# A change to a kernel

A Trainium2 kernel in raw Bass. Each change is traced through the code before it is run; then its result is given, and at the end why.

## The inputs

From the reference program:

~~~python
D_MODEL = 1024
BATCH = 1
SEQ = 256
DEPTH = 1
LRU_WIDTH = 1024
LRU_HEADS = 16
LRU_HEAD_DIM = LRU_WIDTH // LRU_HEADS
LRU_CONV = 4
LRU_C = 8.0
HYENA_WIDTH = 1024
HYENA_ORDER = 2
HYENA_CONV = 3
FILTER_EMB = 33
FILTER_BANDS = (FILTER_EMB - 1) // 2
FILTER_HIDDEN = 64
DECAY_FAST = 0.3
DECAY_SLOW = 1.5
DECAY_TARGET = 1e-2
N_BRANCHES = 2
IN_COLS = 2 * LRU_WIDTH + (HYENA_ORDER + 1) * HYENA_WIDTH + N_BRANCHES * D_MODEL
N_EXPERTS = 16
CAPACITY_FACTOR = 2
D_FF_EXPERT = 2 * D_MODEL
EPS = 1e-6
DEPTH_2 = 2
CHUNK = 64
N_MEM = 256
HEAD_DIM = 64
A_HEADS = 6
A_WIDTH = A_HEADS * HEAD_DIM
A_DECAY_LORA = 32
A_ICLR_LORA = 32
A_VRES_LORA = 32
A_GATE_LORA = 64
A_GN_EPS = 64e-5
A_PROJ = 3 * A_WIDTH + A_DECAY_LORA + A_ICLR_LORA + A_GATE_LORA
B_HEADS = 6
B_WIDTH = B_HEADS * HEAD_DIM
B_PREV_CHUNKS = 8
B_BAND = (B_PREV_CHUNKS + 1) * CHUNK
REL_MAX = 256
N_REL = CHUNK - 1 + REL_MAX + 1
C_GROUPS = 4
C_GROUP_DIM = 64
C_WIDTH = C_GROUPS * C_GROUP_DIM
X_HEADS = 4
def setup_inputs(seed=0):
    out = dict(first_inputs(seed))
    for name, value in second_inputs(seed + 1).items():
        if name != "x":
            out[name + "_2"] = value
    return out
def setup_inputs(seed=0):
    import zlib
    import numpy as np
    out = dict(_drawn_inputs(seed))
    spreads = {}
    factors = {'g_mix': 3.905,
     'lru_b_r': 8.0,
     'lru_b_i': 8.0,
     'conv_b_b': 8.0,
     'filt_b1': 5.806,
     'filt_b2': 2.816,
     'filt_freq': 8.0,
     'g_ffn': 3.399,
     'g_final': 4.459,
     'a_k_k_2': 8.0,
     'a_gn_b_2': 6.207,
     'b_q_gain_2': 5.756,
     'b_k_gain_2': 5.164,
     'norm_cross_2': 4.269,
     'norm_mem_2': 2.908,
     'x_q_gain_2': 4.378,
     'x_k_gain_2': 4.433}
    for name, (base, spread) in spreads.items():
        noise = np.random.default_rng([zlib.crc32(name.encode()), seed]).standard_normal(out[name].shape)
        drawn = base * np.exp(spread * noise) if base else spread * noise
        out[name] = __import__('jax').numpy.asarray(drawn.astype(out[name].dtype))
    for name, factor in factors.items():
        out[name] = (out[name] * factor).astype(out[name].dtype)
    return out
~~~

## The kernel

This version passes the check below. Parts that the changes do not touch are left out, as marked.

~~~python
import math
from contextlib import ExitStack
import numpy as np
import concourse.bass as bass
from concourse import mybir
F32 = mybir.dt.float32
F32R = mybir.dt.float32r
ALU = mybir.AluOpType
ACT = mybir.ActivationFunctionType
AXX = mybir.AxisListType.X
P = 128
T = 256
TT = T // P
D = 1024
KD = D // P
# ... lines 16 to 20 left out
EXPERTS, CAP, FE = 16, 32, 2048
# ... lines 22 to 35 left out
    cols, at = {}, 0
# ... lines 37 to 51 left out
    cols, at = {}, 0
# ... lines 53 to 58 left out
def constants():
# ... lines 60 to 96 left out
    tt = np.linspace(0.0, 1.0, T, dtype=f4)[:, None]
# ... lines 98 to 100 left out
    lo, hi = math.log(1e-2) / 1.5, math.log(1e-2) / 0.3
# ... lines 102 to 105 left out
    for part, first, count in (("a_x", 0, 4), ("hy_v", 8, 4), ("hy_x1", 12, 4), ("hy_x2", 16, 4),
                               ("a_gate", 4, 4), ("gates", 20, 8)):
# ... lines 108 to 111 left out
    after = []
# ... lines 113 to 127 left out
class Banks:
    def __init__(self, plan, banks, sems):
        self.banks, self.sems, self.reader, self.count, self.at = banks, sems, [], [], {}
        seen = {"act": 0, "dve": 0, None: 0}
        for g, (key, reader) in enumerate(plan):
# ... lines 133 to 137 left out
    def bank(self, key):
        return self.banks[self.at[key] % 4]
    def was_read(self, eng, key):
        g = self.at[key]
        eng.wait_ge(self.sems[self.reader[g]], self.count[g])
    def claim(self, pe, key):
        g = self.at[key]
        assert g == self.next, (key, g, self.next)
        self.next += 1
        if g >= 4 and self.reader[g - 4]:
            pe.wait_ge(self.sems[self.reader[g - 4]], self.count[g - 4])
        return self.banks[g % 4]
def dense_plan():
    plan = []
    for part, count, reader in (("a_x", 4, "dve"), ("hy_v", 4, "dve"), ("hy_x1", 4, "dve"), ("hy_x2", 4, "dve"),
                                ("a_gate", 4, "act"), ("gates", 8, "act"),
                                ("w_a_out", 4, "dve"), ("w_b_out", 4, "dve"), ("w_o", 4, "dve")):
# ... lines 155 to 167 left out
def small_plan():
    plan = []
    def add(reader, *key):
        plan.append((key, reader))
    add("act", "norm", "g_mix")
# ... lines 173 to 181 left out
    for n in range(2):
        for half in range(2):
            for tt in range(TT):
                for d in range(2):
                    add("dve", "taps", n, half, tt, d)
        for half in range(2):
            for m in range(4):
                add("act", "spec_k", n, half, m)
        for half in range(2):
            for f in range(2):
                for im in range(2):
# ... lines 193 to 204 stand in the diff
    for l in range(LAYERS):
        add("act", "norm", f"norm_ffn1{l}")
        for i in range(4):
            add("dve", "ffn1", l, i)
        add("act", "norm", f"norm_mix{l}")
        for i in range(3):
            add("act", "qk_norm", l, i)
# ... lines 212 to 234 left out
        for tt in range(TT):
# ... lines 236 to 268 left out
def program(nc, A, out):
    ctx = ExitStack()
    with ctx:
        def sb(name, shape, dt=F32):
            return ctx.enter_context(nc.sbuf_tensor(name, shape, dt))
# ... lines 274 to 278 left out
        def S(name):
            if name not in sems:
                sems[name] = ctx.enter_context(nc.semaphore(name))
            return sems[name]
# ... lines 283 to 288 left out
        sq = sb("sq", [P, KD, T])
        rstd = sb("rstd", [P, T])
        tiny = sb("tiny", [P, 64])
# ... lines 292 to 299 left out
        ctx.enter_context(nc.sbuf_tensor("scr_rest", [P, SCR - 2 * KD * T], F32))
        psd = [ctx.enter_context(nc.psum_tensor(f"psd{i}", [P, 512], F32)) for i in range(4)]
        psx = [ctx.enter_context(nc.psum_tensor(f"psx{i}", [P, 512], F32)) for i in range(4)]
        def at(kib, *shape, parts=P):
            n = math.prod(shape)
            v = scr[0:parts, int(kib * 256):int(kib * 256) + n]
            assert kib * 256 + n <= SCR
            names = " ".join("abcd"[:len(shape)])
            return v if len(shape) == 1 else v.rearrange(
                f"p ({names}) -> p {names}", **{k: s for k, s in zip("abcd", shape)})
        def pc(name, i=0, lo=0, hi=P):
            return par[lo:hi, PCOL[name] + i:PCOL[name] + i + 1]
        def cst(name, n):
            return con[:, CCOL[name]:CCOL[name] + n]
        ident, ones, bones = cst("ident", P), cst("ones", P), cst("bones", P)
        eps_col = con[:, CCOL["eps"]:CCOL["eps"] + 1]
        gneps_col = con[:, CCOL["gneps"]:CCOL["gneps"] + 1]
        plan, MOE, after = stream_plan()
        AFTER = MOE + EXPERTS * ESLOTS
        SN = {(k, i): n for n, (k, i, _, _) in enumerate(plan)}
# ... lines 320 to 335 left out
        XB = Banks(small_plan(), psx, x_read)
        def slot_of(key):
            return SN[key if key in SN else (key, key[3])]
        def d_ready(eng, key):
            eng.wait_ge(slots_done, slot_of(key) + 1)
            return DB.bank(key)
        def x_ready(eng, *key):
            eng.wait_ge(x_done, XB.at[key] + 1)
            return XB.bank(key)
# ... lines 345 to 357 left out
        def cut_ahead(cutter, key):
            n = slot_of(key)
            last = max(s for s in dense_slots if (s < MOE) == (n < MOE))
            for l in range(LAYERS):
                if n <= SN[(("mix_in", l), 10)]:
                    last = min(last, SN[(("mix_in", l), 10)])
            cutter.upto(min(dense_slots[min(dense_at[n] + 2, len(dense_slots) - 1)], last))
        def prime(cutter, key):
            cutter.upto(dense_slots[dense_at[slot_of(key)] + 1])
        def m2(bank):
            return bank[:, :].rearrange("p (m t) -> p m t", m=2)
        def tri(bank, n=P):
            return bank[:, 0:HP * n].rearrange("p (q n) -> p q n", q=HP)
        NORMS = ["g_mix", "g_ffn", "g_final"]
        for l in range(LAYERS):
            NORMS += [f"norm_ffn1{l}", f"norm_mix{l}", f"norm_cross{l}", f"norm_ffn2{l}"]
        sq_ready, h_ready = S("sq_ready"), S("h_ready")
        def x_made(eng, part, l, i):
            if part == "g_final":
                eng.wait_ge(h_ready, 4 * NORMS.index(part) + i + 1)
            elif part in ("moe_acc", "ffn1", "ffn2"):
                XB.was_read(eng, (part, i) if l is None else (part, l, i))
            else:
                DB.was_read(eng, (part if l is None else (part, l), i))
# ... lines 382 to 387 left out
        v_tok, x1_tok, x2 = at(32, TT, D), at(40, TT, D), at(48, 8, T)
        bd, lr, li, le, lh = at(56, 4, 8, P), at(72, 8, T), at(80, 8, T), at(88, 8, T), sq
        w3h, decay, taps_s, taps_d = at(56, 2, 2, 512, parts=64), at(64, TT, D), hx_at(0, TT, D), hx_at(8, TT, D)
        spec_k, spec_y = at(72, 4, D), hx_at(0, 4, D)
        fwd, inv = at(0, TT, 2 * T), at(4, 4, T)
        filt_w, zT = rstd, at(72, T, parts=33)
        gated = at(88, 8, T)
        h_tok, onehot = at(0, TT, D), at(8, TT, EXPERTS, CAP)
        weighted, PT, xs = at(12, TT, 4, CAP), at(13, T), at(14, KD, CAP)
        aff, lg, slots = at(15, TT, 16), at(15.25, TT, 16), at(15.5, TT, 16)
# ... lines 398 to 403 stand in the diff
        kv_st, k_sq, k_rs, k_gain = at(26, 512), at(28, 2, T), at(30, T), at(15.75, LAYERS, 2)
        kv = nc.dram_tensor("kv", (LAYERS, 8, P, 512), F32, kind="Internal").ap()
        sg, fa = at(0, 2, 2, T), at(4, 2, 2, T)
        fa_hi, fa_lo = (halves[:, i * 1024:(i + 1) * 1024].rearrange("p (f i t) -> p f i t", f=2, i=2) for i in (2, 3))
        ycat, pb, ts = at(0, 8, T), at(8, NPB, T), at(29, 10, T)
        al, rt, be, kt = at(39, HP, T), at(42, HP, T), at(45, HP, T), at(48, HP, T)
        rs3 = al
        rq = tiny[:, 52:64]
        v_tm, ab, bm, km = hx_at(8, TT, AW), at(85.5, 6, P), at(51, HP, P), at(57, HP, P)
        MATS = {n: [at(63 + 1.5 * (2 * i + p), HP, P) for p in range(2)] for i, n in enumerate(
# ... lines 414 to 419 left out
        yc2, spread = sq[:, 0:2, :].rearrange("p a t -> p (a t)")[:, 0:AW], at(90, 6, 64)
        sqf = sq[:, :, :].rearrange("p a t -> p (a t)")
# ... lines 422 to 429 left out
        mn_hi, mn_lo = (halves[:, i * 2048:(i + 1) * 2048].rearrange("p (k t) -> p k t", k=KD) for i in (0, 1))
        xk, xv, xq = at(64, 8, T), at(80, TT, D), at(32, 8, T)
# ... lines 432 to 435 left out
        squares_of = {g: late_sq for g in NORMS if g.startswith(("norm_ffn", "norm_mix", "norm_cross"))}
        SUMMED = [g for g in NORMS if g in squares_of]
# ... lines 438 to 441 left out
        def _(pe):
            act_halves = (h_hi, h_lo)
            def done(ins):
                ins.then_inc(x_done, 1)
            def cut(n, **kw):
                j = dense_at[n]
                pe.wait_ge(lo_cut, 2 * j + 1)
                name = list(kw)[0]
                return [w[j % 2][:, :].rearrange(f"p ({name} c) -> p {name} c", **kw) for w in (w_hi, w_lo)]
            def rest_cut(n):
                pe.wait_ge(lo_cut, 2 * dense_at[n] + 2)
            def three(o, w, a, start, stop, **kw):
# ... lines 454 to 481 stand in the diff
                by_piece = g is not None or ready is not None
                tiles = [(m, k) for k in range(KD) for m in range(2)] if by_piece else [
                    (m, k) for m in range(2) for k in range(KD)]
                for m, k in tiles:
                    if g is not None and m == 0 and k % 2 == 0:
                        pe.wait_ge(h_ready, 4 * NORMS.index(g) + k // 2 + 1)
                    if ready and m == 0 and k % 2 == 0:
                        pe.wait_ge(S(ready[0]), ready[1] + k // 2 + 1)
                    if m == 0 and k == KD // 2:
                        rest_cut(slot_of(key))
                    c = slice(m * P, (m + 1) * P)
                    first = (m, k) == (0, 0) if by_piece else k == 0
                    mm = three(b[:, m, :], [v[:, k, c] for v in w], [v[:, k, :] for v in rhs],
                               first, k == KD - 1, skip_group_check=by_piece)
                mm.then_inc(slots_done, 1)
            def ffn(which, l):
                for f in range(FSTEPS + 1):
                    if f < FSTEPS:
                        dense((which, l, "gate", f), g=f"norm_{which}{l}" if f == 0 else None)
                        if f == 0:
                            norm(f"norm_{which}{l}")
                        dense((which, l, "up", f))
                    e = f - 1
                    if f:
# ... lines 506 to 510 left out
                        def down(i, dt):
                            c = slice(dt * P, (dt + 1) * P)
                            return three(acc[dt // 2][:, dt % 2, :], [v[:, i, c] for v in w],
                                         [v[:, e % 2, i, :] for v in (fa_hi, fa_lo)],
                                         e == 0 and i == 0 and dt % 2 == 0, e == FSTEPS - 1 and i == 1,
                                         skip_group_check=True)
# ... lines 517 to 583 left out
            for n in range(2):
                pe.wait_ge(S(f"w3_in{n}"), 16)
                for half in range(2):
                    for tt in range(TT):
                        for d in range(2):
                            b = XB.claim(pe, ("taps", n, half, tt, d))
                            done(pe.matmul(b[:, :], sq[0:64, 2, tt * P:(tt + 1) * P], w3h[:, d, half, :],
# ... lines 591 to 619 left out
                            mm = pe.matmul(b[:, :], inv[:, m, tt * P:(tt + 1) * P],
                                           spec_y[:, m, half * 512:(half + 1) * 512], start=(m == 0), stop=(m == 3))
                    else:
                        for c in range(2):
                            for m in range(4):
                                mm = pe.matmul(m2(b)[:, c, :], spec_y[:, m, (2 * i + c) * P:(2 * i + c + 1) * P],
                                               inv[:, m, :], start=(m == 0), stop=(m == 3))
                    done(mm)
# ... lines 628 to 660 stand in the diff
                               skip_group_check=True)
            mm.then_inc(S("x_moved"), 1)
            pe.wait_ge(S("slotT"), 1)
            for tt in range(TT):
                mm = pe.transpose(psd[3][:, tt * 16:tt * 16 + 16], slotT[:, tt * P:(tt + 1) * P], ident[0:16, 0:16])
            mm.then_inc(S("slots_turned"), 1)
            XB.was_read(pe, ("h_tok", 1, 1))
            turn = psd[0][:, :].rearrange("p (b n) -> p b n", b=4)
# ... lines 669 to 672 left out
            def expert(pair, e, keys):
                first = e * ESLOTS
                pe.wait_ge(S("onehot"), 1)
                for k in range(KD):
                    for tt in range(TT):
                        mm = pe.matmul(psd[0][:, k * CAP:(k + 1) * CAP], h_tok[:, tt, k * P:(k + 1) * P],
# ... lines 679 to 682 left out
                for t in range(16):
                    s = first + t
                    landed(pair, s)
                    for j in range(4):
                        mm = pe.matmul(psd[t // 8][32 * j:32 * j + 32, :], xs[:, t % 8, :],
                                       e_ring[s % ERING][:, j * 512:(j + 1) * 512], start=(t % 8 == 0), stop=(t % 8 == 7),
                                       skip_group_check=True)
# ... lines 690 to 694 left out
                for tt in range(TT):
                    mm = pe.transpose(psd[1][:, tt * P:(tt + 1) * P],
# ... lines 697 to 708 left out
                for t in range(0, 8, 2):
                    for q in (t, t + 1):
                        landed(pair, first + 16 + q)
                    for half in range(2):
                        for j in range(4):
                            n, kt_ = first + 16 + t + j // 2, 2 * t + j
                            mm = pe.matmul(psd[2 + half][32 * j:32 * j + 32, :],
                                           actT[:, kt_ % 4, 32 * (kt_ // 4):32 * (kt_ // 4) + 32],
                                           down_rows(n)[:, j % 2, half * 512:(half + 1) * 512], start=(t == 0), stop=(t == 6),
                                           skip_group_check=True)
# ... lines 719 to 739 left out
            for l in range(LAYERS):
# ... lines 741 to 758 left out
                key = (("mix_in", l), 10)
# ... lines 760 to 829 left out
                def turned(tt, names):
                    for x_ in names:
# ... lines 832 to 834 left out
                        elif tt == 0:
                            pe.wait_ge(S("rw_scaled"), 4 * l + "abk".index(x_) + 1)
# ... lines 837 to 848 left out
                def from_state(b, g):
                    DB.was_read(pe, (("state", l), g - 1))
                    c = g % 4
                    for q in range(HP):
                        for p in range(2):
                            mm = pe.matmul(tri(b)[rows[p], q, c * CH:(c + 1) * CH], Xs[rows[p], g - 1, q, :],
                                           RT[rows[p], q, c * CH:(c + 1) * CH], start=False, stop=(c == 3),
                                           skip_group_check=True)
# ... lines 857 to 876 left out
                def mix_out_part(i, ks, flag, first=False, last=False):
                    key = (("mix_out", l), i)
# ... lines 879 to 1077 left out
        def _(act):
            def read(ins):
                ins.then_inc(x_read["act"], 1)
            def copy(o, i):
                return act.activation(o, i, ACT.Copy)
            def cut_weights(j, n, half):
# ... lines 1084 to 1087 left out
                act.activation(w_hi[j % 2][:, c], ring[n % RING][:, c], ACT.Copy).then_inc(hi_cut, 1)
            cutter = Cutter(act, cut_weights)
            pieces = [0]
            def cut_act(src, hi, ready=None):
# ... lines 1092 to 1096 left out
                copy(hi, src).then_inc(S("act_hi_cut"), 1)
            ffn_pieces = [0]
            def cut_acts(src, hi, pieces_=range(4), mid=None):
                for i in pieces_:
                    two = slice(2 * i, 2 * i + 2)
# ... lines 1102 to 1104 left out
            def norm(g, part=None, l=None, src=None, hi=h_hi, each=None, between=None, before_cut=None, mid=None):
                q = NORMS.index(g)
                src = x if src is None else src
                if q and part != "g_final":
                    act.wait_ge(h_ready, 4 * q)
                for i in range(4):
                    if each:
                        each(i)
                    if part:
                        x_made(act, part, l, i)
                    act.activation(sq[:, 2 * i:2 * i + 2, :], src[:, 2 * i:2 * i + 2, :],
                                   ACT.Square).then_inc(sq_ready, 1)
                if between:
                    between()
                b = x_ready(act, "norm", g)
                read(act.activation(rstd[:, :], b[:, 0:T], ACT.Sqrt, bias=eps_col, scale=1.0 / D))
                if before_cut:
                    before_cut()
                if hi is not None:
                    cut_acts(h, hi, mid=mid)
            def scaled_hi(g, i, hi):
                pieces[0] += 1
                ffn_pieces[0] += 1
                for k in (2 * i, 2 * i + 1):
                    ins = act.activation(hi[:, k, :], x[:, k, :], ACT.Copy, scale=pc(g, k))
                ins.then_inc(S("act_hi_cut"), 1)
            def late_norm(g, part, l, first, each=None, hi=h_hi):
                for i in range(4):
# ... lines 1133 to 1135 left out
                    two = slice(2 * i, 2 * i + 2)
                    scaled_hi(g, i, hi)
                    act.activation(late_sq[:, two, :], x[:, two, :], ACT.Square).then_inc(sq_ready, 1)
# ... lines 1139 to 1156 left out
            act.activation(tiny[:, 16:32], tiny[:, 0:16], ACT.Exp, scale=-1.0).then_inc(S("lam_exp"), 1)
# ... lines 1158 to 1166 left out
            def lru(d, first, second):
                if d:
                    act.wait_ge(S("lru_scan"), 1)
                for kind, (dst, bias) in enumerate(((lr, "lru_b_r"), (li, "lru_b_i"))):
                    for i in range(4):
                        b = m2(x_ready(act, "lru", d, kind, i))
                        for m in range(2):
                            c = 2 * i + m
                            ins = act.activation(dst[:, c, :], b[:, m, :], ACT.Sigmoid, bias=pc(bias, 8 * d + c))
                        read(ins)
                act.drain()
                for c in range(KD):
                    act.activation(le[:, c, :], lr[:, c, :], ACT.Exp, scale=tiny[:, 48 + 8 * d + c:49 + 8 * d + c])
                cut_ahead(cutter, first)
                act.drain()
                for c in range(KD):
                    act.activation(lr[:, c, :], lr[:, c, :], ACT.Exp, scale=tiny[:, 32 + 8 * d + c:33 + 8 * d + c])
                act.drain().then_inc(S("lru_exp"), 1)
                cut_ahead(cutter, second)
                act.wait_ge(S("lru_neg"), d + 1)
                act.activation(le[:, :, :], le[:, :, :], ACT.Sqrt, bias=1.0).then_inc(S("lru_mult"), 1)
            def gates(i):
                if i < 7:
                    cut_ahead(cutter, ("gates", i))
# ... lines 1191 to 1193 left out
            for i in range(4):
                cut_ahead(cutter, ("a_gate", i))
# ... lines 1196 to 1203 left out
            cut_ahead(cutter, ("gates", 7))
            for i in range(2):
                cut_ahead(cutter, ("w_a_out", 2 * i))
                act.wait_ge(S("filt_red"), i + 1)
                act.activation(sq[0:64, 1 + i, :], sq[0:64, 1 + i, :], ACT.Sin).then_inc(S("filt_sin"), 1)
            cut_ahead(cutter, ("w_a_out", 3))
            for tt in (0, 1):
                act.activation(decay[:, tt, :], decay[:, 1, :], ACT.Exp,
                               scale=con[:, CCOL["negt"] + tt:CCOL["negt"] + tt + 1])
                act.drain()
            act.drain().then_inc(S("decay"), 1)
            for n in range(2):
                for half in range(2):
                    for m in range(4):
                        b = x_ready(act, "spec_k", n, half, m)
                        read(copy(spec_k[:, m, half * 512:(half + 1) * 512], b[:, :]))
            cut_acts(x2, h_hi)
# ... lines 1221 to 1237 stand in the diff
                    act.wait_ge(slots_done, PAIR * pair + first + 8)
                    act.activation(sg_e, psd[0][:, :], ACT.Silu).then_inc(S("sg_e"), 1)
                    act.wait_ge(S("turned"), 2 * pair + e + 1)
                    copy(actT[:, :, :], psd[0][:, :].rearrange("p (b n) -> p b n", b=4)).then_inc(S("actT"), 1)
                    act.wait_ge(S("kv_made"), 2 * pair + e + 1)
                    if keys:
                        act.activation(k_sq, m2(psd[0]), ACT.Square).then_inc(S("k_squared"), 1)
                    act.wait_ge(S("kv_stage_free"), 32 * pair + 16 * e + 16)
                    copy(kv_st, psd[0][:, :]).then_inc(S("kv_read"), 1)
                    act.wait_ge(slots_done, PAIR * pair + first + ESLOTS)
                    copy(ye[:, 0, :], psd[2][:, :]).then_inc(S("ye_ready"), 1)
                    if keys:
                        act.wait_ge(S("k_summed"), 2 * pair + e + 1)
                        act.activation(k_rs, psd[1][:, 0:T], ACT.Sqrt, bias=eps_col,
                                       scale=1.0 / 256).then_inc(S("k_root"), 1)
# ... lines 1253 to 1261 left out
            norm("g_final", "moe_acc", hi=None)
            for l in range(LAYERS):
# ... lines 1264 to 1272 left out
                for i in range(11):
                    cut_ahead(cutter, (("mix_in", l), i))
                    if 5 <= i < 8:
                        DB.was_read(act, (("mix_in", l), i))
                        act.activation(sq[:, 2 * i - 10:2 * i - 8, :], pb[:, 2 * i:2 * i + 2, :],
                                       ACT.Square).then_inc(S("qk_sq"), 1)
                    if i == 8:
                        b = x_ready(act, "qk_norm", l, 0)
                        read(act.activation(rq, b[:, 0:12], ACT.Sqrt, bias=eps_col, scale=1.0 / 64))
                        for n in range(2):
                            b = m2(x_ready(act, "qk_norm", l, 1 + n))
                            read(act.activation(rs3[:, 2 * n:2 + n, :], b[:, 0:2 - n, :], ACT.Sqrt, bias=eps_col,
                                                scale=1.0 / 64))
# ... lines 1286 to 1288 left out
                for hd in range(6):
                    act.wait_ge(S("score_max"), 6 * l + hd + 1)
                    for it, (lo_, hi_) in enumerate(((0, P), (P, AW))):
                        act.activation(prob[:, hd, lo_:hi_], prob[:, hd, lo_:hi_], ACT.Exp,
                                       bias=tiny[:, 2 * hd + it:2 * hd + it + 1],
                                       accum_out=tiny[:, 12 + 2 * hd + it:13 + 2 * hd + it])
# ... lines 1295 to 1302 left out
                for m in range(2):
                    ins = act.activation(ycat[:, 6 + m, :], b[:, m, :], ACT.Copy, scale=pc(f"c_pool_scale{l}", m))
                read(ins)
                act.wait_ge(S("kk_raw"), l + 1)
                act.activation(sq[:, 0:3, :], kk, ACT.Square).then_inc(S("kk_sq"), 1)
# ... lines 1308 to 1312 left out
                for kind, (dst, bias) in enumerate(((rt, "a_w0"), (aa, "a_a0"), (gg, None))):
                    for i in range(2):
                        b = m2(x_ready(act, "lora", l, kind, i))
                        for m in range(2 if i == 0 else 1):
                            j = 2 * i + m
                            ins = copy(dst[:, j, :], b[:, m, :]) if bias is None else act.activation(
                                dst[:, j, :], b[:, m, :], ACT.Sigmoid, bias=pc(f"{bias}{l}", j))
                        read(ins)
                if l:
                    b = x_ready(act, "vdown", l)
                    read(copy(vtmp, b[0:32, 0:T]))
                    for i in range(2):
                        b = m2(x_ready(act, "vup", l, i))
                        for m in range(2 if i == 0 else 1):
                            j = 2 * i + m
                            ins = act.activation(yy[:, j, :], b[:, m, :], ACT.Sigmoid, bias=pc("a_v0", j))
# ... lines 1329 to 1331 left out
                act.activation(e3, be[:, :, :], ACT.Exp, scale=-rate).then_inc(S("decay_exp"), 1)
                act.activation(e2, kt[:, :, :], ACT.Exp, scale=rate).then_inc(S("decay_exp"), 1)
                act.activation(e1, kt[:, :, :], ACT.Exp, scale=-rate).then_inc(S("decay_exp"), 1)
# ... lines 1335 to 1345 left out
                def gn_square(tt):
                    act.wait_ge(S("y_mean"), 2 * l + tt + 1)
                    act.activation(yc2.rearrange("p (q t) -> p q t", q=HP), yy[:, :, tt * P:(tt + 1) * P],
                                   ACT.Square).then_inc(S("yc_sq"), 1)
                def gn_root(tt):
                    b = x_ready(act, "var", l, tt)
                    read(act.activation(tiny[:, 6 * tt:6 * tt + 6], b[:, 0:6], ACT.Sqrt, bias=gneps_col,
                                        scale=1.0 / 64))
                for x_ in "akv":
                    turned(0, x_)
                for tt in range(TT):
                    for name, dst in (("P2", "P2"), ("P2T", "P2T"), ("P4", "P4"), ("P4T", "P4T"), ("P8", "P2"),
# ... lines 1358 to 1369 left out
                        if tt == 0 and name == "P4T":
                            copy(h_hi[:, 3:8, :], ycat[:, 3:8, :]).then_inc(S("mix_rest_hi"), 1)
# ... lines 1372 to 1379 left out
                def mix_hi(tt):
                    tok = slice(tt * P, (tt + 1) * P)
                    act.wait_ge(S("mix_made"), 2 * l + tt + 1)
                    copy(h_hi[:, 0:3, tok], ycat[:, 0:3, tok]).then_inc(S("mix_hi"), 1)
# ... lines 1384 to 1387 left out
                late_norm(f"norm_cross{l}", "mix_out", l, (("x_q", l), 0),
                          each=lambda i: cut_ahead(cutter, (("mix_out", l), i)) if i < 3 else None, hi=mn_hi)
                for i in range(4):
                    cut_ahead(cutter, (("x_q", l), i))
                    DB.was_read(act, (("x_q", l), i))
                    act.activation(sqq[:, 2 * i:2 * i + 2, :], xq[:, 2 * i:2 * i + 2, :],
                                   ACT.Square).then_inc(S("x_sq"), 1)
                b = x_ready(act, "xnorm", l, "q", 0)
                read(act.activation(rq[:, 0:8], b[:, 0:8], ACT.Sqrt, bias=eps_col, scale=1.0 / 256))
                for hd in range(4):
                    act.wait_ge(S("xscore_max"), 4 * l + hd + 1)
                    for it in range(TT):
                        j = 2 * hd + it
                        act.activation(xprob[:, j, :], xprob[:, j, :], ACT.Exp, bias=tiny[:, j:j + 1],
                                       accum_out=tiny[:, 12 + j:13 + j])
# ... lines 1403 to 1407 left out
                late_norm(f"norm_ffn2{l}", "x_o", l, ("ffn2", l, "gate", 0),
                          each=lambda i: cut_ahead(cutter, (("x_o", l), i)) if i < 3 else None)
                ffn("ffn2", l)
        @block.vector
        def _(dve):
            def read(ins):
                ins.then_inc(x_read["dve"], 1)
            def dread(ins):
                ins.then_inc(d_read["dve"], 1)
# ... lines 1417 to 1430 left out
            def low(src, hi, lo, i, flag):
                two = slice(2 * i, 2 * i + 2)
                cut_act(src[:, two, :], hi[:, two, :], lo[:, two, :]).then_inc(S(flag), 1)
            def cut_acts(src, flag=None, pieces_=range(4)):
                dve.drain().then_inc(S("act_made"), len(pieces_))
                for i in pieces_:
                    two = slice(2 * i, 2 * i + 2)
# ... lines 1438 to 1440 left out
            def norm(g, dst=None, src=None, halves_=(h_hi, h_lo), before_cut=None, mid=None):
                src = x if src is None else src
                XB.was_read(dve, ("norm", g))
                dve.reciprocal(rstd[:, :], rstd[:, :])
                dve.drain()
                dst = h if dst is None else dst
                if before_cut:
                    before_cut()
                for i in range(5):
                    if i < 4:
                        for k in (2 * i, 2 * i + 1):
                            ins = dve.scalar_tensor_tensor(out=dst[:, k, :], in0=src[:, k, :], scalar=pc(g, k),
                                                           in1=rstd[:, :], op0=ALU.mult, op1=ALU.mult)
                        ins.then_inc(S("act_made") if halves_ else h_ready, 1)
                    if i and halves_:
                        two = slice(2 * i - 2, 2 * i)
                        cut_act(dst[:, two, :], *(v[:, two, :] for v in halves_)).then_inc(h_ready, 1)
                if mid:
                    mid()
            def scaled_low(g, i, hi, lo):
                pieces[0] += 1
                dve.wait_ge(S("act_hi_cut"), pieces[0])
                for k in (2 * i, 2 * i + 1):
                    ins = dve.scalar_tensor_tensor(out=lo[:, k, :], in0=x[:, k, :], scalar=pc(g, k),
                                                   in1=hi[:, k, :].bitcast(F32), op0=ALU.mult, op1=ALU.subtract)
                ins.then_inc(h_ready, 1)
# ... lines 1467 to 1534 left out
            def conv(b, dst, taps, centre, w, bias):
                b = m2(b)
                order = [centre] + [j for j in range(taps) if j != centre]
                for j in order:
                    o = j - centre
                    for m in range(2):
                        if o == 0:
                            ins = dve.tensor_scalar(dst[m], b[:, m, :], w(j, m), bias(m), ALU.mult, ALU.add)
                        else:
                            a0, a1 = max(0, -o), T - max(0, o)
                            ins = dve.scalar_tensor_tensor(out=dst[m][:, a0:a1], in0=b[:, m, a0 + o:a1 + o],
# ... lines 1546 to 1597 left out
            for i in range(4):
                two = slice(2 * i, 2 * i + 2)
                tt_(le[:, two, :], le[:, two, :], ga[:, two, :], ALU.mult).then_inc(S("act_made"), 1)
# ... lines 1601 to 1630 left out
            for n in range(2):
# ... lines 1632 to 1646 left out
                for half in range(2):
                    XB.was_read(dve, ("spec_k", n, half, 3))
                    cs = slice(half * 512, (half + 1) * 512)
# ... lines 1650 to 1662 left out
                for i in range(4):
                    b = x_ready(dve, "inv", n, i)
                    if n == 0:
                        tt, cs = i % 2, slice((i // 2) * 512, (i // 2 + 1) * 512)
# ... lines 1667 to 1672 left out
            for i in range(4):
                cut_ahead(cutter, ("w_b_out", i))
                b = m2(d_ready(dve, ("w_b_out", i)))
                two = slice(2 * i, 2 * i + 2)
                dread(tt_(sq[:, two, :], b, gs[:, KD + 2 * i:KD + 2 * i + 2, :], ALU.mult))
                dve.drain()
                tt_(gated[:, two, :], gated[:, two, :], sq[:, two, :], ALU.add).then_inc(S("act_made"), 1)
                low(gated, mn_hi, mn_lo, i, "merged")
            for i in range(4):
                cut_ahead(cutter, ("w_o", i))
# ... lines 1683 to 1689 stand in the diff
            read(tt_(lg, b, tiny[:, 4:6].unsqueeze(2).broadcast_to([P, TT, 16]), ALU.subtract))
            dve.drain().then_inc(S("lg_shift"), 1)
            dve.wait_ge(S("aff_exp"), 1)
            dve.reciprocal(tiny[:, 2:4], tiny[:, 0:2])
            dve.drain()
            tt_(aff, aff, tiny[:, 2:4].unsqueeze(2).broadcast_to([P, TT, 16]), ALU.mult)
# ... lines 1696 to 1707 stand in the diff
            dve.tensor_tensor_scan(slotT, ones16, msk, 0.0, ALU.mult, ALU.add)
            dve.drain()
            tt_(slotT, slotT, msk, ALU.mult)
            dve.drain().then_inc(S("slotT"), 1)
            dve.wait_ge(S("slots_turned"), 1)
            dve.tensor_copy(slots, psd[3][:, 0:32].rearrange("p (t e) -> p t e", t=TT))
            dve.drain()
            for tt in range(TT):
                tt_(onehot[:, tt, :, :], cst("iota", CAP).unsqueeze(1).broadcast_to([P, EXPERTS, CAP]),
                    slots[:, tt, :].unsqueeze(2).broadcast_to([P, EXPERTS, CAP]), ALU.is_equal)
            dve.drain().then_inc(S("onehot"), 1)
            XB.was_read(dve, ("norm_mem",))
            dve.reciprocal(rmem, rmem).then_inc(S("mem_root"), 1)
# ... lines 1721 to 1723 left out
            def expert(pair, e, keys):
                first = MOE + e * ESLOTS
                dve.wait_ge(S("xs_made"), 2 * pair + e + 1)
                dve.tensor_copy(xs[:, :, :].rearrange("p k c -> p (k c)"), psd[0][:, 0:T]).then_inc(S("xs_ready"), 1)
                for tt in range(TT):
                    tt_(weighted[:, tt, :, :],
                        onehot[:, tt, bass.ds(2 * pair + e, 1), :].broadcast_to([P, 4, CAP]),
                        aff[:, tt, bass.ds(2 * pair + e, 1)].unsqueeze(2).broadcast_to([P, 4, CAP]), ALU.mult)
# ... lines 1732 to 1734 left out
                tt_(act_e, psd[1][:, :], sg_e, ALU.mult).then_inc(S("act_e"), 1)
                dve.wait_ge(S("PT_made"), 2 * pair + e + 1)
                dve.tensor_copy(PT, psd[1][:, 0:T]).then_inc(S("PT_ready"), 1)
                dve.wait_ge(slots_done, PAIR * pair + first + ESLOTS)
                dve.tensor_copy(ye[:, 1, :], psd[3][:, :]).then_inc(S("ye_ready"), 1)
                if keys:
                    dve.wait_ge(S("k_root"), 2 * pair + e + 1)
                    dve.reciprocal(k_rs, k_rs)
                    dve.drain()
                    dve.wait_ge(S("kv_read"), 2 * pair + e + 1)
                    for m in range(2):
                        c = slice(m * T, (m + 1) * T)
# ... lines 1747 to 1757 left out
            for l in range(LAYERS):
# ... lines 1759 to 1852 left out
                def masked(tt, name, n=64):
                    for p in range(2):
                        b = tri(x_ready(dve, name, l, tt, p), n)
                        for dst, mk in {"A": (("Aoff", "off32"), ("A", "low16")), "AT": (("AT", "up16"),),
                                        "BT": (("BT", "up32"),), "CT": (("CT", "upi32"),),
                                        "DT": (("DT", "upi32"),)}[name]:
                            ins = tt_(MATS[dst][p], b, mask(mk, n), ALU.mult)
# ... lines 1860 to 1893 left out
                def bonus():
                    for i in range(2):
                        b, m = m2(x_ready(dve, "bonus", l, 0, i)), 2 - i
                        two = slice(2 * i, 2 * i + m)
# ... lines 1898 to 1908 left out
                for tt in range(TT):
# ... lines 1910 to 1924 left out
                    if tt == 0:
                        for j in range(HP):
                            ins = dve.scalar_tensor_tensor(out=bonus_in[:, j, :], in0=r_[:, j, :],
                                                           scalar=pc(f"a_r_k{l}", j), in1=k_[:, j, :], op0=ALU.mult,
                                                           op1=ALU.mult)
                        ins.then_inc(S("rk_ready"), 1)
# ... lines 1931 to 1962 left out
                def evict(part, i):
# ... lines 1964 to 1966 left out
                    two = slice(2 * i, 2 * i + 2)
# ... lines 1968 to 2007 left out
        def _(pool):
            def load(dst, src, flag):
                pool.dma_start(dst, src).then_inc(S(flag), 16)
            def sum_squares(g):
                s, q = squares_of.get(g, sq), 4 * NORMS.index(g)
                pool.wait_ge(sq_ready, q + 2)
                pool.tensor_tensor(s[:, 0:2, :], s[:, 0:2, :], s[:, 2:4, :], ALU.add)
                pool.wait_ge(sq_ready, q + 4)
# ... lines 2016 to 2038 left out
            for i in range(4):
                two = mem[:, 2 * i:2 * i + 2, :]
# ... lines 2041 to 2045 left out
            pool.drain().then_inc(S("mem_squared"), 1)
# ... lines 2047 to 2104 left out
        def _(sp):
            def slot(n, src, words=SLOT):
                if n >= RING:
                    sp.wait_ge(lo_cut, 2 * (n - RING + 1))
                sp.dma_start(ring[n % RING][:, 0:words], src).then_inc(land[n % RING], 16)
            sp.dma_start(x[:, :, :], A["xT"].rearrange("(k p) t -> p k t", p=P)).then_inc(S("x_in"), 16)
            sp.dma_start(con[:, :], A["consts"]).then_inc(S("con_in"), 16)
            sp.dma_start(par[:, :], A["params"]).then_inc(S("par_in"), 16)
            for n, (_, _, name, i) in enumerate(plan):
                slot(n, A[name][i])
            def expert_slot(s, pair):
# ... lines 2116 to 2123 left out
                sp.dma_start(dst, src).then_inc(e_land[s % ERING], 16)
            for s in range(ERING):
                if s == ERING_SCR:
                    sp.wait_ge(S("z_cut"), 1)
                elif s == ERING_SCR + 5:
                    sp.wait_ge(S("merged"), 4)
                elif ERING_RING <= s < ERING_RING + RING:
                    sp.wait_ge(lo_cut, 2 * (MOE - RING + s - ERING_RING + 1))
                elif s == ERING_CUT:
                    sp.wait_ge(slots_done, MOE - 1)
                elif s == ERING_CUT + 2:
                    sp.wait_ge(slots_done, MOE)
                expert_slot(s, 0)
# ... lines 2137 to 2142 stand in the diff
                    sp.wait_ge(slots_done, PAIR * pair + (MOE + s - ERING + 1))
                    expert_slot(s, pair)
                    if s == 16 + ERING - 1:
                        sp.wait_ge(S("kv_made"), 2 * pair + 1)
                        kv_slot(1, pair)
                    if s == ESLOTS + 16 + ERING - 1:
                        sp.wait_ge(S("kv_made"), 2 * pair + 2)
                        kv_slot(0, pair + 1)
            for s in range(ERING, PAIR):
                sp.wait_ge(slots_done, PAIR * (EXPERTS // 2 - 1) + MOE + s - ERING + 1)
                expert_slot(s, EXPERTS // 2 - 1)
                if s == 16 + ERING - 1:
                    sp.wait_ge(S("kv_made"), EXPERTS - 1)
                    kv_slot(1, EXPERTS // 2 - 1)
            for m, (_, _, name, (l, i)) in enumerate(after):
                n = AFTER + m
                if m < RING:
                    sp.wait_ge(slots_done, FREE + ERING_RING + m + 1)
                else:
                    sp.wait_ge(lo_cut, 2 * (dense_at[n - RING] + 1))
# ... lines 2163 to 2169 left out
                sp.dma_start(dst, src).then_inc(land[n % RING], 16)
            x_made(sp, "ffn2", LAYERS - 1, 3)
            sp.dma_start(out.rearrange("(k p) t -> p k t", p=P), x[:, :, :]).then_inc(S("out_stored"), 16)
            sp.wait_ge(S("out_stored"), 16)
# ... lines 2174 to 2212 left out
        "w_o": tiles(a["w_o"][0]),
# ... lines 2214 to 2242 left out
~~~

## The check

Each version is built for the chip and then run in the instruction-level simulator with its race detector on. The run must end, and the outputs must be finite and agree with the reference within bounds. A version can fail by a data race, a semaphore race, a deadlock, NaN or inf, wrong values, a read of memory that it has not written, or a refusal by the build. The simulator fills memory that was never written with NaN and refuses most reads of bytes that still belong to an earlier tile. The race detector takes semaphore waits and drains, with what follows from them, as order. Queue order serves between TensorE's matmuls and transposes, except in the row-tile case below; on another engine it does not order a compute instruction's write after an earlier compute instruction's read, whatever the distance. It also counts as data races, when nothing orders them, two engines on one PSUM bank and 32-partition quadrant, reads included; two matmuls from different row tiles of one tiling mode into one bank and quadrant; and two Pool instructions in which different Q7 cores both read or both write the same 16 partitions, the cores being counted from each operand's start partition. A wait on an engine's compute instruction covers its earlier compute instructions. Most reads of SBUF or PSUM bytes last written under another tensor's name are refused, padding included.

## Change 1, to the kernel above

~~~diff
--- before.py
+++ after.py
@@ -193,12 +193,11 @@
                     add("dve", "spec_u", n, half, f, im)
         for i in range(4):
             add("dve", "inv", n, i)
-    add("act", "norm", "g_ffn")
-    add("act", "norm_mem")
     add("dve", "router")
     for tt in range(TT):
         for i in range(2):
             add("act", "h_tok", tt, i)
+    add("act", "norm_mem")
     for i in range(4):
         add("dve", "moe_acc", i)
     add("act", "norm", "g_final")
@@ -398,6 +397,7 @@
         sg_e, act_e, actT, ye = at(16, 512), at(18, 512), at(20, 4, P), at(22, 2, 512)
         wk, msk, slotT, ones16 = (at(26 + i, T, parts=16) for i in range(4))
         top8 = at(30, 8, parts=16)
+        router_sq, token_rs = at(32, KD, T), tiny[:, 6:8]
         wr = v_first[:, 0, 0:KD * EXPERTS].rearrange("p (k e) -> p k e", k=KD)
         mem, mem_sq, rmem = at(40, KD, T), at(22, 2, 2, T), at(31, T)
         mem_n, kv_w = (x, sq), at(32, SLOT)
@@ -454,28 +454,37 @@
                 for i, (u, v) in enumerate(((0, 0), (0, 1), (1, 0))):
                     mm = pe.matmul(o, w[u], a[v], start=start and i == 0, stop=stop and i == 2, **kw)
                 return mm
-            def norm(g, first=0, last=4):
+            def norm(g):
                 q = NORMS.index(g)
-                b = XB.bank(("norm", g)) if first else XB.claim(pe, ("norm", g))
+                b = XB.claim(pe, ("norm", g))
                 if g in SUMMED:
                     pe.wait_ge(squares_summed, SUMMED.index(g) + 1)
                     for k in range(2):
                         mm = pe.matmul(b[:, 0:T], ones, squares_of.get(g, sq)[:, k, :], start=(k == 0), stop=(k == 1))
                     done(mm)
                     return
-                for k in range(2 * first, 2 * last):
+                for k in range(KD):
                     if k % 2 == 0:
                         pe.wait_ge(sq_ready, 4 * q + k // 2 + 1)
-                    mm = pe.matmul(b[:, 0:T], ones, squares_of.get(g, sq)[:, k, :], start=(k == 0), stop=(k == KD - 1),
-                                   skip_group_check=True)
-                if last == 4:
+                    mm = pe.matmul(b[:, 0:T], ones, squares_of.get(g, sq)[:, k, :], start=(k == 0), stop=(k == KD - 1))
+                done(mm)
+            def route(i):
+                q = NORMS.index("g_ffn")
+                b = XB.bank(("router",)) if i else XB.claim(pe, ("router",))
+                pe.wait_ge(sq_ready, 4 * q + i + 1)
+                for k in (2 * i, 2 * i + 1):
+                    for tt in range(TT):
+                        mm = pe.matmul(b[:, 32 + tt:33 + tt], router_sq[:, k, tt * P:(tt + 1) * P], ones[:, 0:1],
+                                       start=(k + tt == 0), stop=(k == KD - 1), skip_group_check=True)
+                if i == 3:
+                    mm.then_inc(S("token_squares"), 1)
+                pe.wait_ge(h_ready, 4 * q + i + 1)
+                for k in (2 * i, 2 * i + 1):
+                    for tt in range(TT):
+                        mm = pe.matmul(b[:, tt * 16:tt * 16 + 16], h[:, k, tt * P:(tt + 1) * P], wr[:, k, :],
+                                       start=False, stop=(k == KD - 1), skip_group_check=True)
+                if i == 3:
                     done(mm)
-            def then_norm(key, g, ready, rhs=act_halves):
-                for i in range(4):
-                    dense((key, i), rhs, ready=None if i else ready)
-                    if i > 1:
-                        norm(g, i - 2, i - 1)
-                norm(g, 2)
             def dense(key, rhs=act_halves, g=None, ready=None):
                 b = m2(DB.claim(pe, key))
                 w = cut(slot_of(key), k=KD)
@@ -628,33 +637,32 @@
             pe.wait_ge(S("z_cut"), 1)
             for i in range(4):
                 dense(("w_b_out", i))
-            then_norm("w_o", "g_ffn", ("merged", 0), (mn_hi, mn_lo))
-            b = XB.claim(pe, ("norm_mem",))
-            pe.wait_ge(S("mem_squared"), 1)
-            for i in range(2):
-                mm = pe.matmul(b[:, 0:T], ones, mem_sq[:, 0, i, :], start=(i == 0), stop=(i == 1))
-            done(mm)
-            b = XB.claim(pe, ("router",))
             pe.wait_ge(S("wr_in"), 16)
-            for tt in range(TT):
-                for k in range(KD):
-                    if tt == 0 and k % 2 == 0:
-                        pe.wait_ge(h_ready, 4 * NORMS.index("g_ffn") + k // 2 + 1)
-                    mm = pe.matmul(b[:, tt * 16:tt * 16 + 16], h[:, k, tt * P:(tt + 1) * P], wr[:, k, :],
-                                   start=(k == 0), stop=(k == KD - 1))
-            done(mm)
-            for tt in range(TT):
+            for i in range(4):
+                dense(("w_o", i), (mn_hi, mn_lo), ready=None if i else ("merged", 0))
+                if i > 1:
+                    route(i - 2)
+            route(2)
+            route(3)
+            def token_rows(tt):
                 for i in range(2):
                     b = XB.claim(pe, ("h_tok", tt, i))
                     for c in range(4):
                         mm = pe.transpose(b[:, c * P:(c + 1) * P], h[:, 4 * i + c, tt * P:(tt + 1) * P], ident)
                     done(mm)
+            token_rows(0)
             for i in range(4):
                 DB.claim(pe, ("moe", i))
             pe.wait_ge(S("aff"), 1)
             for tt in range(TT):
                 mm = pe.transpose(psd[2][0:16, tt * P:(tt + 1) * P], aff[:, tt, :], ident)
             mm.then_inc(S("aff_turned"), 1)
+            token_rows(1)
+            b = XB.claim(pe, ("norm_mem",))
+            pe.wait_ge(S("mem_squared"), 1)
+            for i in range(2):
+                mm = pe.matmul(b[:, 0:T], ones, mem_sq[:, 0, i, :], start=(i == 0), stop=(i == 1))
+            done(mm)
             acc = [m2(XB.claim(pe, ("moe_acc", i))) for i in range(4)]
             for k in range(KD):
                 mm = pe.matmul(acc[k // 2][:, k % 2, :], ident, x[:, k, :], start=(k % 2 == 0), stop=False,
@@ -1221,17 +1229,28 @@
             for i in range(4):
                 cut_ahead(cutter, ("w_b_out", i))
                 cut_acts(gated, mn_hi, (i,))
-            norm("g_ffn", "w_o", hi=None, each=lambda i: cut_ahead(cutter, ("w_o", i)))
-            b = x_ready(act, "norm_mem")
-            read(act.activation(rmem, b[:, 0:T], ACT.Sqrt, bias=eps_col, scale=1.0 / D))
+            for i in range(4):
+                cut_ahead(cutter, ("w_o", i))
+                x_made(act, "w_o", None, i)
+                two = slice(2 * i, 2 * i + 2)
+                act.activation(router_sq[:, two, :], x[:, two, :], ACT.Square).then_inc(sq_ready, 1)
+                if i == 2:
+                    act.activation(tiny[:, 8:9], eps_col, ACT.Sqrt)
+            act.wait_ge(S("token_squares"), 1)
+            act.activation(token_rs, XB.bank(("router",))[:, 32:34], ACT.Sqrt, bias=eps_col,
+                           scale=1.0 / D).then_inc(S("token_root"), 1)
             act.wait_ge(S("lg_shift"), 1)
             for tt in range(TT):
-                act.activation(aff[:, tt, :], lg[:, tt, :], ACT.Exp, accum_out=tiny[:, tt:tt + 1])
+                act.activation(aff[:, tt, :], lg[:, tt, :], ACT.Exp, scale=token_rs[:, tt:tt + 1],
+                               accum_out=tiny[:, tt:tt + 1])
             act.drain().then_inc(S("aff_exp"), 1)
             for tt in range(TT):
                 for i in range(2):
                     b = x_ready(act, "h_tok", tt, i)
-                    read(copy(h_tok[:, tt, i * 512:(i + 1) * 512], b[:, :]))
+                    read(act.activation(h_tok[:, tt, i * 512:(i + 1) * 512], b[:, :], ACT.Copy,
+                                        scale=token_rs[:, tt:tt + 1]))
+            b = x_ready(act, "norm_mem")
+            read(act.activation(rmem, b[:, 0:T], ACT.Sqrt, bias=eps_col, scale=1.0 / D))
             act.drain().then_inc(S("kv_stage_free"), 16)
             def expert(pair, e, keys):
                     first = MOE + e * ESLOTS
@@ -1683,7 +1702,12 @@
                 b = m2(d_ready(dve, ("w_o", i)))
                 two = slice(2 * i, 2 * i + 2)
                 dread(tt_(x[:, two, :], b, x[:, two, :], ALU.add))
-            norm("g_ffn", halves_=None)
+                dve.drain()
+                for k in (2 * i, 2 * i + 1):
+                    ins = dve.tensor_scalar(h[:, k, :], x[:, k, :], pc("g_ffn", k), None, ALU.mult)
+                ins.then_inc(h_ready, 1)
+            dve.wait_ge(S("token_root"), 1)
+            dve.reciprocal(token_rs, token_rs)
             b = x_ready(dve, "router")[:, 0:32].rearrange("p (t e) -> p t e", t=TT)
             dve.tensor_reduce(tiny[:, 4:6], b, AXX, ALU.max)
             dve.drain()
@@ -1696,12 +1720,12 @@
             dve.drain().then_inc(S("aff"), 1)
             dve.memset(ones16, 1.0)
             dve.wait_ge(S("aff_turned"), 1)
-            dve.tensor_copy(wk, psd[2][0:16, 0:T])
-            for _ in range(CAP // 8):
-                dve.drain()
-                dve.max(top8, wk)
-                dve.drain()
-                dve.match_replace(wk, top8, wk, -1.0)
+            for n in range(CAP // 8):
+                left = wk if n else psd[2][0:16, 0:T]
+                dve.drain()
+                dve.max(top8, left)
+                dve.drain()
+                dve.match_replace(wk, top8, left, -1.0)
             dve.drain()
             dve.tensor_scalar(msk, wk, 0.0, None, ALU.is_lt)
             dve.drain()
@@ -2137,6 +2161,7 @@
             def kv_slot(l, j):
                 sp.dma_start(kv_w, A["x_wkv"][l, bass.ds(j, 1), :, :].rearrange("a p c -> (a p) c")).then_inc(
                     S("kv_w_landed"), 16)
+            sp.wait_ge(S("token_squares"), 1)
             kv_slot(0, 0)
             with sp.Fori(0, EXPERTS // 2 - 1) as pair:
                 for s in range(ERING, PAIR + ERING):
~~~

### Trace

1. Hunks in order.
- small_plan: drops ("norm","g_ffn"), moves "norm_mem" after the four "h_tok" entries; psx bank indices shift.
- New names: router_sq at 32 KiB, shape [P,8,256], so 32 to 40 KiB; token_rs = tiny[:, 6:8].
- PE: norm loses its partial form; route(i) accumulates squares into router bank columns 32:34 and logits into 0:32; new semaphore token_squares.
- PE: route interleaved with w_o; token_rows(0), aff transposes, token_rows(1), norm_mem.
- ACT: squares into router_sq, a dummy Sqrt into tiny[:, 8:9], Sqrt of the router bank into token_rs, scale pointers on Exp and the h_tok copies; norm_mem later.
- DVE: h = x·g per piece, reciprocal of token_rs.
- DVE: max and match_replace read psd[2] on the first trip.
- SP: waits token_squares before kv_slot(0, 0).

2. Counts of sq_ready and h_ready. q = NORMS.index("g_ffn") = 1. ACT increments sq_ready once per i, values 5 to 8; route(i) waits 4+i+1 = 5..8. DVE increments h_ready once per i, 5 to 8, matching route's waits. The later `norm("g_final", "moe_acc")` has q = 2 and expects the same totals. The removed ACT norm carried `act.wait_ge(h_ready, 4)`, which guarded sq and rstd; neither is written here now. Counts agree.

3. Flags in the router bank. route(0): k=0, tt=0 has start, output 128 partitions, so it clears the written-bits of the whole bank on all four quadrants. Column 33 and logit columns 0:32 then meet clear bits and overwrite on their first matmul, and accumulate afterwards. For i = 1..3, k+tt is never 0, so no second clear. This is the idiom of the Trainium skill, PSUM — Partial Sum Buffer: one first matmul per bank and quadrant, disjoint columns. The interleaved dense matmuls go to psd banks. Values are sound.

4. Arithmetic. Logit = rs·(x·g·W); Exp gets scale rs on (lg − max), and rs > 0, so the shift stays the true maximum. h_tok after the transpose has tokens on partitions, so token_rs[:, tt] scales the right rows. Equivalent to the earlier form.

5. Deadlock in the interleave? PE order: w_o0, w_o1, w_o2, route(0), w_o3, route(1), route(2), route(3). route(0) needs ACT's square 0 and DVE's h piece 0, both needing only w_o0. w_o3 needs weights cut ahead; cut_ahead at i reaches slot i+2, so w_o3 is cut at i=1, which needs square 0 passed on ACT and trip 0 passed on DVE, neither dependent on route. No cycle from this.

6. ACT read of the router bank against PE writes. In route(3), PE issues four square matmuls (k=6,7; tt=0,1), and `mm.then_inc(S("token_squares"), 1)` fires on the last. PE then does `pe.wait_ge(h_ready, 4 * q + i + 1)` = 8 and issues four logit matmuls into `b[:, tt * 16:tt * 16 + 16]` of the same bank, partitions 0 to 127, ending with `done(mm)`. ACT does `act.wait_ge(S("token_squares"), 1)` and reads `XB.bank(("router",))[:, 32:34]`, all 128 partitions. Does anything order that read against the four logit matmuls?
- After them: ACT would need x_done for "router". It calls XB.bank, not x_ready, and token_squares is raised before those matmuls. No.
- Before them: PE's only wait between is h_ready ≥ 8, raised by DVE's tensor_scalar on trip i=3, which precedes `dve.wait_ge(S("token_root"), 1)` in DVE's stream. What DVE has learned from ACT by then comes through cut waits on earlier ACT instructions, all issued before the Sqrt. PE never waits token_root. No.
Columns 32:34 and 0:32 are disjoint, but the check counts two engines on one bank and quadrant, and the PSUM page of the Trainium skill says a different address in the same bank and quadrant still collides. This pair is unordered on every schedule: a data race.

7. DVE read of that bank. `x_ready(dve, "router")` waits x_done after the logits, and `token_root` covers ACT's read, so DVE's reduce is ordered behind both. The next claim of this bank is four plan entries on: router g, h_tok g+1..g+4, so ("h_tok",1,1) waits DVE's read, which follows token_root. Ordered through that chain.

8. token_rs. ACT writes tiny[:, 6:8], DVE waits token_root, writes the reciprocal in place; `dve.drain()` after the reduce and `dve.drain().then_inc(S("lg_shift"), 1)` precede ACT's `wait_ge(S("lg_shift"), 1)` and its reads as scale. Columns 0:2, 2:4, 4:6 are separate. The dummy write to tiny[:, 8:9] is a column not read in the printed lines nearby; earlier users of tiny 0:16 (the lam Exp on ACT, followed by drains in lru) are done.

9. router_sq, 32 to 40 KiB, overlays v_tok and kv_w. The earlier readers of v_tok lie in the Hyena phase; ACT's square waits d_read of w_o i, which follows PE's w_o matmuls and DVE's earlier work. mem begins at 40, no overlap. kv_w's DMA follows `sp.wait_ge(S("token_squares"), 1)`, which covers the last PE read of router_sq and, through sq_ready, ACT's writes. Whether expert ring slots in scr touch 32 to 40 is set in lines left out.

10. h written by DVE at trip i: earlier readers of h are in omitted lines; the drain orders the read of x after the add. ACT's read of x waits d_read. PE reads h after h_ready.

11. psd[2] on DVE. max and match_replace take one PSUM tensor input each; top8 and wk are SBUF, and the VectorE may read PSUM. The read follows `aff_turned`. The next PE write to psd[2] is after the `slotT` wait, behind DVE drains. wk is fully written by trip 0 before trip 1 reads it.

12. Reordered PE tail. token_rows(1) claims need ACT's reads of earlier entries or DVE's router read; ACT reaches h_tok copies after aff_exp. norm_mem (g+5) waits h_tok(0,0). DVE's `XB.was_read(dve, ("norm_mem",))` comes after onehot, which needs slots_turned; PE reaches that after moe_acc claims, which wait ACT reads only up to norm_mem, and ACT needs nothing later from DVE. No cycle.

13. Weighing. Counts, flags, arithmetic and the kv_w overlay close. The one fault that the printed lines show is step 6: ACT's Sqrt reads the router bank while PE's last logit matmuls write it, with no semaphore chain either way. It holds on every schedule and comes before anything later. The forecast is a data race reported as a PSUM bank conflict.

Verdict before the run: it fails with a data race (chance of passing: 4 in 100).

### Result

The version failed with a data race.

~~~text
PsumBankConflict: PSUM bank conflict (core 0): Activation READ(psx3) and the earlier PE WRITE(psx3) both use PSUM bank 7, partitions 0-31, and nothing orders them: the earlier instruction is PE instruction #2154 and engine Activation is only synchronized with PE instructions through #2150.
Prior Instruction I-2455 :  PE Matmult out=[dt.float32@psx3_set+16:[[512, 128], [1, 16]]] in=[dt.float32@v_first_set+112:[[768, 128], [1, 16]], dt.float32@sq_set+1920:[[2048, 128], [1, 128]]] start_tensor_calc=False stop_tensor_calc=True tile_size=(128, 128) tile_position=(0, 0)  update:S[small_done]++1
Current Instruction I-15179 : ACT Activation wait:S[token_squares]>=1 out=[dt.float32@tiny_set+6:[[64, 128], [1, 2]]] in=[dt.float32@psx3_set+32:[[512, 128], [1, 2]], dt.float32@con_set+1636:[[1640, 128], [1, 1]], 0.0009765625, 0] func=ActivationFunctionType.Sqrt  update:S[token_root]++1
~~~

## Trying a fix

Step 6 found this fault: PE Matmult I-2455, the one that raises small_done, is the last of route(3)'s logit matmuls into psx3, and Activation I-15179 is its Sqrt on token_squares. ACT is ordered only through PE #2150, four before #2154. The Sqrt needs the router's x_done wait.

~~~diff
--- before.py
+++ after.py
@@ -1237,6 +1237,6 @@
                 if i == 2:
                     act.activation(tiny[:, 8:9], eps_col, ACT.Sqrt)
-            act.wait_ge(S("token_squares"), 1)
-            act.activation(token_rs, XB.bank(("router",))[:, 32:34], ACT.Sqrt, bias=eps_col,
+            b = x_ready(act, "router")
+            act.activation(token_rs, b[:, 32:34], ACT.Sqrt, bias=eps_col,
                            scale=1.0 / D).then_inc(S("token_root"), 1)
             act.wait_ge(S("lg_shift"), 1)
~~~

x_ready makes ACT wait for the logit group's last matmul, so every router write precedes the Sqrt. DVE still waits token_root before reading the bank, and its read gates the reuse by h_tok (1, 1). No cycle arises: route(3) needs only squares and h pieces issued before this wait. No count changes, and token_squares still serves SP. The risk left is a hidden overlap of router_sq or tiny in left-out lines, or a value bound. Chance of passing: 84 in 100.

The patched version passed the check.

The check passes, which confirms that the forecast's doubts, `router_sq`, `tiny` and a value bound, were unfounded there; the patched version was not run on a chip. The patch cures the fault: the Sqrt now has a semaphore after all logit writes. It gives up the early root, since the Sqrt can no longer overlap `route(3)`'s four logit matmuls. `token_squares` now serves only `kv_slot(0, 0)`. The printed lines show no second place to mend.

## Why change 1 failed

The deciding rule is in the check and in the Trainium skill, PSUM — Partial Sum Buffer: two engines may not use one bank and quadrant at once, even at disjoint columns. Before the change the sums of squares had their own plan entry, and ACT read them after `x_ready(act, "norm", g)`.

By that page a chip is harmed when the accesses overlap: a collision error, status 1004, and possibly wrong data in `token_rs`, less of it for small footprints.

The trace in hindsight. The forecast was right, and step 6 decided it. Three side remarks are false, and none bears on the fault. The message gives the operand `h[:, 7, 128:256]` as `sq_set+1920` (7·256 + 128), so `h` lies in `sq`. Step 2's "neither is written here now" therefore holds for ACT only, since DVE's write of `h` writes `sq`. Step 10 placed the earlier readers of `h` in omitted lines, but one is printed: `tt_(gated[:, two, :], gated[:, two, :], sq[:, two, :], ALU.add)` in the `w_b_out` loop. Step 12 says that the claims of `token_rows(1)` need ACT's reads or DVE's router read. With the router at g, the claim of `("h_tok", 1, 0)` at g+3 waits for DVE's read of `("inv", 1, 3)` at g-1, and only `("h_tok", 1, 1)` waits for the router read, so neither claim itself waits on ACT's read count; the finding of no cycle stands. Steps 8, 9 and 10 rested partly on left-out lines (earlier users of `tiny`, the ring slots near 32 to 40 KiB, earlier readers of `h`). The patched version keeps `router_sq`, the writes of `token_rs` and `h`, the `psd[2]` reads and the wait before `kv_slot(0, 0)`, so its pass settles these doubts for the check, with ACT's Sqrt placed after the logits, and not for the chip.

To carry over. When a change packs two matmul results into spare columns of one PSUM bank and signals one of them early, list the PE writes into that bank issued after the increment. A ScalarE or VectorE read released by that increment must be ordered against them by bank and quadrant, not by column.
